# Weight units kept in DRAM as hi/lo halves after their first split and reloaded ready-made by later token blocks

A Trainium2 kernel in Tile, reviewed for correctness before it was run.

## The reference

~~~python
import functools
import jax, jax.numpy as jnp
from jax import lax
import numpy as np
D_MODEL = 1024
BATCH = 1
SEQ = 2048
DEPTH = 1
DEC_BATCH = 8
DEC_SEQ = 8
PAST_LEN = 16384
PAGE_SIZE = 128
HEAD_DIM = 64
N_Q_HEADS = D_MODEL // 128
N_KV_HEADS = N_Q_HEADS // 4
GQA_GROUP = N_Q_HEADS // N_KV_HEADS
ATTN_W = N_Q_HEADS * HEAD_DIM
KV_W = N_KV_HEADS * HEAD_DIM
WINDOW = 128
RWKV_HEAD = 64
N_RWKV_HEADS = D_MODEL // 128
RWKV_W = N_RWKV_HEADS * RWKV_HEAD
DECAY_LORA = 64
AAA_LORA = 64
GATE_LORA = 128
RWKV_IN_W = 3 * RWKV_W + DECAY_LORA + AAA_LORA + GATE_LORA
GATE_W = 2 * D_MODEL
IN_W = ATTN_W + 2 * KV_W + RWKV_IN_W + GATE_W
D_FF = ((8 * D_MODEL // 3 + 127) // 128) * 128
CONV_W = 3
NORM_EPS = 1e-6
LNX_EPS = 64e-5
kernel_name = "hybrid_swa_sink_rwkv7_convffn_step"
def rmsnorm(x, g):
    xf = x.astype(jnp.float32)
    y = xf * lax.rsqrt(jnp.mean(xf * xf, axis=-1, keepdims=True) + NORM_EPS)
    return (y * g.astype(jnp.float32)).astype(x.dtype)
def softmax_with_sink(s, mask, sink):
    s = jnp.where(mask, s.astype(jnp.float32), -jnp.inf)
    sk = sink.astype(jnp.float32)[:, :, None, None]
    m = jnp.maximum(jnp.max(s, axis=-1, keepdims=True), sk)
    p = jnp.exp(s - m)
    return p / (jnp.sum(p, axis=-1, keepdims=True) + jnp.exp(sk - m))
def attn_prompt(q, k, v, sinks):
    B, T = q.shape[:2]
    nb = T // WINDOW
    qb = q.reshape(B, nb, WINDOW, N_KV_HEADS, GQA_GROUP, HEAD_DIM)
    kb = k.reshape(B, nb, WINDOW, N_KV_HEADS, HEAD_DIM)
    vb = v.reshape(B, nb, WINDOW, N_KV_HEADS, HEAD_DIM)
    pad = ((0, 0), (1, 0), (0, 0), (0, 0), (0, 0))
    kcat = jnp.concatenate([jnp.pad(kb[:, :-1], pad), kb], axis=2)
    vcat = jnp.concatenate([jnp.pad(vb[:, :-1], pad), vb], axis=2)
    s = jnp.einsum('bnqhgd,bnkhd->bnhgqk', qb, kcat) * (HEAD_DIM ** -0.5)
    i = np.arange(WINDOW)[:, None]
    c = np.arange(2 * WINDOW)[None, :]
    dist = WINDOW + i - c
    band = (dist >= 0) & (dist <= WINDOW)
    valid = (np.arange(nb)[:, None, None] > 0) | (c >= WINDOW)[None]
    mask = jnp.asarray(band[None] & valid)[None, :, None, None]
    p = softmax_with_sink(s, mask, sinks.reshape(N_KV_HEADS, GQA_GROUP))
    o = jnp.einsum('bnhgqk,bnkhd->bnqhgd', p.astype(v.dtype), vcat)
    return o.reshape(B, T, ATTN_W), k[:, -WINDOW:], v[:, -WINDOW:]
def attn_sample(q, k, v, cache_k, cache_v, sinks):
    B, S = q.shape[:2]
    kcat = jnp.concatenate([cache_k.astype(k.dtype), k], axis=1)
    vcat = jnp.concatenate([cache_v.astype(v.dtype), v], axis=1)
    qh = q.reshape(B, S, N_KV_HEADS, GQA_GROUP, HEAD_DIM)
    s = jnp.einsum('bqhgd,bkhd->bhgqk', qh, kcat) * (HEAD_DIM ** -0.5)
    i = np.arange(S)[:, None]
    c = np.arange(WINDOW + S)[None, :]
    dist = i + WINDOW - c
    mask = jnp.asarray((dist >= 0) & (dist <= WINDOW))
    p = softmax_with_sink(s, mask, sinks.reshape(N_KV_HEADS, GQA_GROUP))
    o = jnp.einsum('bhgqk,bkhd->bqhgd', p.astype(v.dtype), vcat)
    return o.reshape(B, S, ATTN_W), kcat[:, -WINDOW:], vcat[:, -WINDOW:]
def rwkv7_scan(S0, r, w, k, v, a, b):
    def step(S, inp):
        rt, wt, kt, vt, at, bt = inp
        sa = jnp.einsum('bhij,bhj->bhi', S, at)
        S = S * wt[:, :, None, :] + sa[..., None] * bt[:, :, None, :] + vt[..., None] * kt[:, :, None, :]
        return S, jnp.einsum('bhij,bhj->bhi', S, rt)
    xs = tuple(jnp.moveaxis(t.astype(jnp.float32), 1, 0) for t in (r, w, k, v, a, b))
    S, y = lax.scan(step, S0.astype(jnp.float32), xs)
    return jnp.moveaxis(y, 0, 1), S
def rwkv7_mixer(pb, shift_prev, S0, mu, w0, w_up, a0, a_up, g_up, k_k, k_a, r_k, lnx_w, lnx_b):
    B, T = pb.shape[:2]
    prev = jnp.concatenate([shift_prev[:, None].astype(pb.dtype), pb[:, :-1]], axis=1)
    xs = pb + (prev - pb) * mu
    o1, o2, o3 = RWKV_W, 2 * RWKV_W, 3 * RWKV_W
    o4, o5 = o3 + DECAY_LORA, o3 + DECAY_LORA + AAA_LORA
    r, k, v = xs[..., :o1], xs[..., o1:o2], xs[..., o2:o3]
    wd, ad, gd = xs[..., o3:o4], xs[..., o4:o5], xs[..., o5:]
    w = -jax.nn.softplus(-(w0 + jnp.tanh(wd) @ w_up)) - 0.5
    decay = jnp.exp(-jnp.exp(w.astype(jnp.float32)))
    a = jax.nn.sigmoid(a0 + ad @ a_up)
    g = jax.nn.sigmoid(gd) @ g_up
    hs = (B, T, N_RWKV_HEADS, RWKV_HEAD)
    kk = (k * k_k).reshape(hs).astype(jnp.float32)
    kk = kk / jnp.maximum(jnp.sqrt(jnp.sum(kk * kk, axis=-1, keepdims=True)), 1e-12)
    k = k * (1 + (a - 1) * k_a)
    rh, kh, vh, ah = r.reshape(hs), k.reshape(hs), v.reshape(hs), a.reshape(hs)
    y, S = rwkv7_scan(S0, rh, decay.reshape(hs), kh, vh, -kk, kk * ah.astype(jnp.float32))
    mean = jnp.mean(y, axis=-1, keepdims=True)
    var = jnp.mean(jnp.square(y - mean), axis=-1, keepdims=True)
    y = ((y - mean) * lax.rsqrt(var + LNX_EPS)).reshape(B, T, RWKV_W)
    y = y * lnx_w.astype(jnp.float32) + lnx_b.astype(jnp.float32)
    bonus = jnp.sum((rh * kh * r_k).astype(jnp.float32), axis=-1, keepdims=True) * vh.astype(jnp.float32)
    y = (y + bonus.reshape(B, T, RWKV_W)).astype(pb.dtype) * g
    return y, pb[:, -1], S
def conv_ffn(h, conv_prev, w_in, cw, cb, w_out):
    T = h.shape[1]
    u = h @ w_in
    gp, vp = u[..., :D_FF], u[..., D_FF:]
    buf = jnp.concatenate([conv_prev.astype(gp.dtype), gp], axis=1)
    c = cb + sum(cw[j] * buf[:, j:j + T] for j in range(CONV_W))
    return (jax.nn.gelu(c, approximate=True) * vp) @ w_out, buf[:, -(CONV_W - 1):]
def trunk_layer(x, attention, shift_prev, wkv0, conv_prev, norm_attn, w_in, b_gate,
                mu_shift, w0, w_lora_up, a0, a_lora_up, g_lora_up, k_k, k_a, r_k, lnx_w, lnx_b,
                w_branch_attn, w_branch_rwkv, w_out, norm_ffn, w_ffn_in, ffn_conv_w, ffn_conv_b, w_ffn_out):
    B, T = x.shape[:2]
    h = rmsnorm(x, norm_attn)
    p = h @ w_in
    e1, e2, e3, e4 = ATTN_W, ATTN_W + KV_W, ATTN_W + 2 * KV_W, ATTN_W + 2 * KV_W + RWKV_IN_W
    q = p[..., :e1].reshape(B, T, N_Q_HEADS, HEAD_DIM)
    k = p[..., e1:e2].reshape(B, T, N_KV_HEADS, HEAD_DIM)
    v = p[..., e2:e3].reshape(B, T, N_KV_HEADS, HEAD_DIM)
    o_attn, win_k, win_v = attention(q, k, v)
    o_rwkv, shift_new, wkv_new = rwkv7_mixer(p[..., e3:e4], shift_prev, wkv0, mu_shift, w0, w_lora_up,
                                             a0, a_lora_up, g_lora_up, k_k, k_a, r_k, lnx_w, lnx_b)
    gates = jax.nn.sigmoid(p[..., e4:] + b_gate)
    merged = gates[..., :D_MODEL] * (o_attn @ w_branch_attn) + gates[..., D_MODEL:] * (o_rwkv @ w_branch_rwkv)
    x = x + merged @ w_out
    f, conv_new = conv_ffn(rmsnorm(x, norm_ffn), conv_prev, w_ffn_in, ffn_conv_w, ffn_conv_b, w_ffn_out)
    return x + f, win_k, win_v, shift_new, wkv_new, conv_new
def setup_inputs(seed: int = 0) -> dict:
    key = jax.random.key(seed)
    ks = jax.random.split(key, 32)
    f32 = jnp.float32
    def nrm(k, shape, scale):
        return jax.random.normal(k, shape, f32) * scale
    L = DEPTH
    return {
        "x_prompt": nrm(ks[0], (BATCH, SEQ, D_MODEL), 1.0),
        "x_sample": nrm(ks[1], (DEC_BATCH, DEC_SEQ, D_MODEL), 1.0),
        "cache_win_k": nrm(ks[2], (L, DEC_BATCH, WINDOW, N_KV_HEADS, HEAD_DIM), 1.0),
        "cache_win_v": nrm(ks[3], (L, DEC_BATCH, WINDOW, N_KV_HEADS, HEAD_DIM), 1.0),
        "state_shift": nrm(ks[4], (L, DEC_BATCH, RWKV_IN_W), 1.0),
        "state_wkv": nrm(ks[5], (L, DEC_BATCH, N_RWKV_HEADS, RWKV_HEAD, RWKV_HEAD), 0.5),
        "state_ffn_conv": nrm(ks[6], (L, DEC_BATCH, CONV_W - 1, D_FF), 1.0),
        "norm_attn": 1.0 + nrm(ks[7], (L, D_MODEL), 0.02),
        "w_in": nrm(ks[8], (L, D_MODEL, IN_W), D_MODEL ** -0.5),
        "b_gate": nrm(ks[9], (L, GATE_W), 0.02),
        "attn_sinks": nrm(ks[10], (L, N_Q_HEADS), 0.5),
        "mu_shift": jax.random.uniform(ks[11], (L, RWKV_IN_W), f32),
        "w0": jax.random.uniform(ks[12], (L, RWKV_W), f32, -4.0, 1.0),
        "w_lora_up": nrm(ks[13], (L, DECAY_LORA, RWKV_W), 0.1 * DECAY_LORA ** -0.5),
        "a0": nrm(ks[14], (L, RWKV_W), 0.1),
        "a_lora_up": nrm(ks[15], (L, AAA_LORA, RWKV_W), 0.1 * AAA_LORA ** -0.5),
        "g_lora_up": nrm(ks[16], (L, GATE_LORA, RWKV_W), GATE_LORA ** -0.5),
        "k_k": 0.85 + nrm(ks[17], (L, RWKV_W), 0.02),
        "k_a": 1.0 + nrm(ks[18], (L, RWKV_W), 0.02),
        "r_k": nrm(ks[19], (L, N_RWKV_HEADS, RWKV_HEAD), 0.1),
        "lnx_w": 1.0 + nrm(ks[20], (L, RWKV_W), 0.02),
        "lnx_b": nrm(ks[21], (L, RWKV_W), 0.02),
        "w_branch_attn": nrm(ks[22], (L, ATTN_W, D_MODEL), ATTN_W ** -0.5),
        "w_branch_rwkv": nrm(ks[23], (L, RWKV_W, D_MODEL), RWKV_W ** -0.5),
        "w_out": nrm(ks[24], (L, D_MODEL, D_MODEL), D_MODEL ** -0.5),
        "norm_ffn": 1.0 + nrm(ks[25], (L, D_MODEL), 0.02),
        "w_ffn_in": nrm(ks[26], (L, D_MODEL, 2 * D_FF), D_MODEL ** -0.5),
        "ffn_conv_w": nrm(ks[27], (L, CONV_W, D_FF), CONV_W ** -0.5),
        "ffn_conv_b": nrm(ks[28], (L, D_FF), 0.02),
        "w_ffn_out": nrm(ks[29], (L, D_FF, D_MODEL), D_FF ** -0.5),
        "norm_final": 1.0 + nrm(ks[30], (D_MODEL,), 0.02),
    }
def reference(x_prompt, x_sample, cache_win_k, cache_win_v, state_shift, state_wkv, state_ffn_conv,
              norm_attn, w_in, b_gate, attn_sinks, mu_shift, w0, w_lora_up, a0, a_lora_up, g_lora_up,
              k_k, k_a, r_k, lnx_w, lnx_b, w_branch_attn, w_branch_rwkv, w_out, norm_ffn, w_ffn_in,
              ffn_conv_w, ffn_conv_b, w_ffn_out, norm_final):
    xp, xs = x_prompt, x_sample
    pk, pv, psh, pwkv, pcv = [], [], [], [], []
    sk, sv, ssh, swkv, scv = [], [], [], [], []
    for l in range(DEPTH):
        weights = (norm_attn[l], w_in[l], b_gate[l], mu_shift[l], w0[l], w_lora_up[l], a0[l], a_lora_up[l],
                   g_lora_up[l], k_k[l], k_a[l], r_k[l], lnx_w[l], lnx_b[l], w_branch_attn[l],
                   w_branch_rwkv[l], w_out[l], norm_ffn[l], w_ffn_in[l], ffn_conv_w[l], ffn_conv_b[l], w_ffn_out[l])
        xp, a1, a2, a3, a4, a5 = trunk_layer(
            xp, functools.partial(attn_prompt, sinks=attn_sinks[l]),
            jnp.zeros((xp.shape[0], RWKV_IN_W), xp.dtype),
            jnp.zeros((xp.shape[0], N_RWKV_HEADS, RWKV_HEAD, RWKV_HEAD), jnp.float32),
            jnp.zeros((xp.shape[0], CONV_W - 1, D_FF), xp.dtype), *weights)
        pk.append(a1); pv.append(a2); psh.append(a3); pwkv.append(a4); pcv.append(a5)
        xs, b1, b2, b3, b4, b5 = trunk_layer(
            xs, functools.partial(attn_sample, cache_k=cache_win_k[l], cache_v=cache_win_v[l], sinks=attn_sinks[l]),
            state_shift[l], state_wkv[l], state_ffn_conv[l], *weights)
        sk.append(b1); sv.append(b2); ssh.append(b3); swkv.append(b4); scv.append(b5)
    y_prompt = rmsnorm(xp, norm_final)
    y_sample = rmsnorm(xs, norm_final)
    return (y_prompt, y_sample,
            jnp.stack(pk), jnp.stack(pv), jnp.stack(psh), jnp.stack(pwkv), jnp.stack(pcv),
            jnp.stack(sk), jnp.stack(sv), jnp.stack(ssh), jnp.stack(swkv), jnp.stack(scv))
_drawn_inputs = setup_inputs
def setup_inputs(seed=0):
    import zlib
    import numpy as np
    out = dict(_drawn_inputs(seed))
    spreads = {}
    factors = {'b_gate': 8.0,
     'attn_sinks': 8.0,
     'w_lora_up': 6.99,
     'k_k': 5.971,
     'k_a': 2.904,
     'lnx_w': 8.0,
     'lnx_b': 8.0,
     'norm_ffn': 2.768,
     'ffn_conv_b': 5.281,
     'norm_final': 2.77}
    for name, (base, spread) in spreads.items():
        noise = np.random.default_rng([zlib.crc32(name.encode()), seed]).standard_normal(out[name].shape)
        drawn = base * np.exp(spread * noise) if base else spread * noise
        out[name] = __import__('jax').numpy.asarray(drawn.astype(out[name].dtype))
    for name, factor in factors.items():
        out[name] = (out[name] * factor).astype(out[name].dtype)
    return out
~~~

## The kernel before

This version passed the check below.

Parts that the change does not touch are left out, as marked.

~~~python
import math
from collections import deque
from contextlib import ExitStack
import numpy as np
import concourse.bass as bass
import concourse.tile as tile
from concourse import mybir
F32 = mybir.dt.float32
F32R = mybir.dt.float32r
I32 = mybir.dt.int32
ACT = mybir.ActivationFunctionType
ALU = mybir.AluOpType
AX = mybir.AxisListType
P = 128
TP, TS = 2048, 64
TT = TP + TS
T = 704
NB = 3
HALF = ((0, 384), (384, 320))
KT = 8
FF = 22
GRP = ((0, 4), (4, 4), (8, 4), (12, 4), (16, 4), (20, 2))
C = 64
TICKS = (0, 3, 6)
LAG = tuple((j, h) for j in range(6) for h in range(2)) + ((6, 0), (7, 0), (6, 1), (7, 1))
LAM = math.exp(-0.5)
EPS = 1e-6
LNX = 64e-5
NEG = -1e30
PAR = {}
# ... lines 31 to 36 left out
NPAR = _n
CST = {}
# ... lines 39 to 43 left out
NCST = _n
def constants():
# ... lines 46 to 50 left out
    put("ident", np.eye(P))
    s, t = i[:, None] % 64, i[None, :] % 64
    late = (i[None, :] >= 64)
    causal = np.where(late, s <= t, s < t)
    put("maskp", causal)
    put("masks", causal & (s // 8 == t // 8))
    head = (i[:, None] // 64 == np.arange(2)[None, :])
    put("sel", head)
    put("selm", head / 64.0)
    put("ones", 1.0)
    same = (i[:, None] // 64 == i[None, :] // 64)
    put("cj", np.eye(P) - same / 64.0)
    put("blk", same)
    d = 128 + i[:, None] - np.arange(256)[None, :]
    put("att", np.where((d >= 0) & (d <= 128), 0.0, NEG))
    m = np.ones(390, np.float32)
# ... lines 67 to 71 left out
    put("m65s", m)
    put("bm", (i[:, None] % 64) // 8 == np.arange(8)[None, :])
    return c
def sample_masks():
    i = np.arange(P)
    out = np.full((P, 2, 192), NEG, np.float32)
    k = np.arange(64)
    tok = i % 8
    for e in range(2):
        b = 4 * e + i // 32
        out[:, e, :128] = np.where(np.arange(128)[None, :] >= tok[:, None], 0.0, NEG)
        ok = (k[None, :] // 8 == b[:, None]) & (k[None, :] % 8 <= tok[:, None])
        out[:, e, 128:] = np.where(ok, 0.0, NEG)
    return out
class Kernel:
    def __init__(self, tc, i, o, es):
        self.tc, self.nc, self.i, self.o, self.es = tc, tc.nc, i, o, es
        pool = lambda name, bufs, **k: es.enter_context(self.pool(name, bufs, **k))
        self.cp = pool("cst", 1)
        self.dp = pool("dram", 1, space=bass.MemoryType.DRAM)
        self.sp = pool("small", 2)
        self.tp = pool("tmp", 3)
        self.wr = pool("wraw", 2)
        self.wp = pool("wsplit", 2)
        self.kp_ = pool("keep", 2)
        self.pb = {k: pool("ps" + k, n, space=bass.MemoryType.PSUM) for k, n in (("d", 3), ("r", 3), ("c", 2))}
        self.nw, self.ahead = 0, {}
        self.streams = {}
    def pool(self, name, bufs=1, **k):
        if "space" not in k:
            k["reuse_waits"] = "tile"
        return self.tc.tile_pool(name=name, bufs=bufs, **k)
    def bank(self, k="r"):
        return self.pb[k].tile([P, 512], F32, tag="ps" + k, name="ps" + k)
    def dbank(self):
        return self.bank("d")
    def tmp(self, name="t"):
        return self.tp.tile([P, 384], F32, tag="t", name=name)
    def ntmp(self, name):
        return self.tp.tile([P, 384], F32, tag="n", name=name, bufs=2)
    def small(self, w, tag):
        return self.sp.tile([P, w], F32, tag=tag, name=tag)
    def par(self, name, k=0, n=1):
        o = PAR[name][0]
        return self.pt[:, o + k:o + k + n]
    def cst(self, name):
        o, w = CST[name]
        return self.ct[:, o:o + w]
    def load_cst(self, pool, name):
        o, w = CST[name]
        t = pool.tile([P, w], F32, name=name)
        self.nc.sync.dma_start(t, self.i["cst"][:, o:o + w])
        return t
    def setup(self):
        nc, cp, dp = self.nc, self.cp, self.dp
        self.cr = {}
        for name in ("cj", "blk"):
            self.cr[name] = cp.tile([P, CST[name][1]], F32R, name=f"{name}r")
            nc.gpsimd.tensor_copy(self.cr[name], self.cst(name))
        der = cp.tile([P, 64], F32, name="der")
        used = [0]
        def derived(name, src, w, s, a):
            t = der[:, used[0]:used[0] + w]
            used[0] += w
            nc.vector.tensor_scalar(t, self.par(src, 0, w), s, a, op0=ALU.mult, op1=ALU.add)
            return t
        self.mu1 = derived("mu1", "mu", 14, -1.0, 1.0)
# ... lines 139 to 145 left out
        self.halo = cp.tile([P, 14], F32, name="halo")
        nc.vector.memset(self.halo, 0.0)
        self.chalo = cp.tile([P, FF, 2], F32, name="chalo")
        nc.vector.memset(self.chalo, 0.0)
        self.S = [cp.tile([P, 4, 64], F32, name=f"S{k}") for k in range(2)]
        nc.vector.memset(self.S[0], 0.0)
        self.sx = 0
        d = lambda name, shape: dp.tile(shape, F32, name=name)
# ... lines 154 to 165 left out
        self.vvd = hh("vvd", [6, 64, 2, 4, 64])
        self.qqd = hh("qqd", [6, P, 4, 64])
        self.bvd = hh("bvd", [4, P, 384])
    def push(self, stream, *gens):
        self.streams.setdefault(stream, deque()).extend([g, 0] for g in gens)
    def tick(self):
        for q in self.streams.values():
            if q:
                if q[0][1] > 0:
                    q[0][1] -= 1
                    continue
                try:
                    q[0][1] = next(q[0][0]) or 0
                except StopIteration:
                    q.popleft()
    def drain(self, *names):
        while any(self.streams.get(n) for n in names):
            for n in names:
                q = self.streams.get(n)
                if q:
                    try:
                        next(q[0][0])
                    except StopIteration:
                        q.popleft()
    def unit(self, src, w=None):
        nc = self.nc
        if w is None:
            w = self.wp.tile([P, 2, 1024], F32R, tag="wp", name="wp")
        raw = self.wr.tile([P, 1024], F32, tag="wr", name="wr")
        self.load = nc.sync.dma_start(raw, src).ins
        nc.scalar.copy(w[:, 0], raw)
        eng = nc.gpsimd if self.nw % 3 else nc.vector
        self.nw += 1
        eng.tensor_tensor(w[:, 1], raw, w[:, 0].bitcast(F32), op=ALU.subtract)
        return w
    def split(self, hi, lo, src, eng=None):
        self.nc.scalar.copy(hi, src)
        (eng or self.nc.vector).tensor_tensor(lo, src, hi.bitcast(F32), op=ALU.subtract)
    def mm3(self, ps, w, act, c0, n, k0=0, nk=8, wk0=None, start=True, stop=True):
        nc = self.nc
        for k in range(nk):
            if (k0 + k) % 8 in TICKS:
                self.tick()
            wk = (k0 + k) if wk0 is None else wk0 + k
            for j, (a, b) in enumerate(((0, 0), (0, 1), (1, 0))):
                nc.tensor.matmul(ps[:, :n], w[:, a, wk * 128:(wk + 1) * 128], act[:, k0 + k, b, c0:c0 + n],
                                 start=(start and k == 0 and j == 0), stop=(stop and k == nk - 1 and j == 2))
    def parts(self, pool, src, n, bufs=1):
        t = pool.tile([P, 2, 384], F32R, tag="parts", name="parts", bufs=bufs)
        self.split(t[:, 0, :n], t[:, 1, :n], src, self.nc.gpsimd)
        return t
    def spread(self, name, pool, src, n, pk):
        t = self.parts(pool, src, n)
        ps = self.bank(pk)
        for u in range(2):
            self.nc.tensor.matmul(ps[:, :n], self.cr[name], t[:, u, :n], start=(u == 0), stop=(u == 1))
        return ps
    def rsqrt(self, m, n, k):
        nc = self.nc
        y = self.small(n, "nwy" + k)
        t = self.small(n, "nwt" + k)
        nc.vector.tensor_scalar(y.bitcast(I32), m.bitcast(I32), 1, None, op0=ALU.logical_shift_right)
        nc.vector.tensor_scalar(y.bitcast(I32), y.bitcast(I32), -1, 0x5F3759DF, op0=ALU.mult, op1=ALU.add)
        for _ in range(3):
# ... lines 230 to 248 left out
    def sums(self, x, n):
        acc = self.tp.tile([P, 384], F32, tag="acc", name="acc", bufs=2)
# ... lines 251 to 254 left out
        nc = self.nc
        if n < 384:
            nc.gpsimd.memset(acc[:, n:], 1.0)
        ps = self.bank(pk)
        for t in range(3):
            nc.tensor.matmul(ps[:, t:t + 1], acc[:, t * 128:(t + 1) * 128], self.cst("ones"), start=True, stop=True)
        return ps
    def rms(self, ps, pk):
        nc = self.nc
        m = self.small(3, "rmsm")
        nc.vector.tensor_scalar(m, ps[:, :3], 1.0 / 1024, EPS, op0=ALU.mult, op1=ALU.add)
        r = self.rsqrt(m, 3, "d")
        return r[:].unsqueeze(2).to_broadcast([P, 3, 128])
    def normed(self, h, k, c0, n, x, pb):
        nc = self.nc
        t = self.ntmp("h")
        nc.vector.scalar_tensor_tensor(t[:, :n], x, self.par("norm_attn", k), pb[:, :n], op0=ALU.mult, op1=ALU.mult)
        self.split(h[:, k, 0, c0:c0 + n], h[:, k, 1, c0:c0 + n], t[:, :n], nc.gpsimd if k % 2 else nc.vector)
    @staticmethod
    def bigtile(pool, tag):
        return pool.tile([P, KT, 2, T], F32R, tag=tag, name=tag)
    def proj(self, b, j):
        if j in self.ahead:
            return self.ahead.pop(j)()
        w = self.unit(self.i["w_in"][j])
        out = []
        for hf, (c0, n) in enumerate(HALF):
            ps = self.dbank()
            self.mm3(ps, w, self.h, c0, n)
            out.append(ps if b else self.timed(ps, hf))
        return out
    def start(self, hp, xp):
        nc = self.nc
        self.pt = self.cp.tile([P, NPAR], F32, name="pt")
        self.ct = self.cp.tile([P, CST["m65"][0]], F32, name="ct")
        xs = [xp.tile([P, KT, 384], F32, tag="x", name="x") for _ in HALF]
        def load(hf, k, step):
            c0, n = HALF[hf]
            nc.sync.dma_start(xs[hf][:, k:k + step, :n], self.i["xT"][:, k:k + step, c0:c0 + n])
        js = (18, 19)
        load(0, 0, 2)
        nc.sync.dma_start(self.pt, self.i["par"])
        w = [self.unit(self.i["w_in"][js[0]])]
        for k in range(2, KT, 2):
            load(0, k, 2)
        nc.sync.dma_start(self.ct, self.i["cst"][:, :CST["m65"][0]])
        w.append(self.unit(self.i["w_in"][js[1]]))
        load(1, 0, 4)
        load(1, 4, 4)
        self.h = self.bigtile(hp, "h")
        self.rb0 = hp.tile([P, T], F32, name="rb0")
        accs = []
        for x, (c0, n), eng in zip(xs, HALF, (nc.vector, nc.gpsimd)):
            acc = self.tp.tile([P, 384], F32, tag="acc", name="acc", bufs=2)
            accs.append(acc)
            for k in range(KT):
                self.scaled(self.h, k, c0, n, x[:, k, :n], "norm_attn")
                self.square(acc[:, :n], x[:, k, :n], k, n, eng)
        self.setup()
        ps = [[self.dbank() for _ in js], [self.dbank()]]
        rms = lambda hf: self.rms(self.rowsums(accs[hf], HALF[hf][1], "c"), "c")
        def spread(r, hf):
            c0, n = HALF[hf]
            nc.scalar.copy(self.rb0[:, c0:c0 + n], self.turned(r, "c")[:, :n])
        for u in range(2):
            self.mm3(ps[0][u], w[u], self.h, *HALF[0])
            if u == 0:
                r = rms(0)
        spread(r, 0)
        self.mm3(ps[1][0], w[0], self.h, *HALF[1])
        r = rms(1)
        first = self.timed(ps[0][0], 0)
        ps[1].append(self.dbank())
        self.mm3(ps[1][1], w[1], self.h, *HALF[1])
        spread(r, 1)
        self.ahead = {js[0]: lambda: [first, self.timed(ps[1][0], 1)],
                      js[1]: lambda: [self.timed(ps[hf][1], hf) for hf in range(2)]}
    def timed(self, ps, hf):
        c0, n = HALF[hf]
# ... lines 334 to 340 left out
    def load_steps(self, b, h):
        nc = self.nc
        for c0, n in HALF:
            def pair(k):
                t = self.tp.tile([P, 2, 384], F32, tag="xv", name="xv", bufs=2)[:, :, :n]
                with self.tc.issue_after(self.load):
                    nc.sync.dma_start(t, self.i["xT"][:, k:k + 2, b * T + c0:b * T + c0 + n])
                return t
            acc = self.tp.tile([P, 384], F32, tag="acc", name="acc", bufs=2)
# ... lines 350 to 356 left out
            for k in range(0, KT, 2):
# ... lines 358 to 360 left out
                yield
    def proj_attn(self, b, js):
        nc = self.nc
        last = b + 1 == NB
        for j in js:
            for hf, ((c0, n), ps) in enumerate(zip(HALF, self.proj(b, j))):
                t = ps
# ... lines 368 to 373 left out
                if hf and last:
                    w, ws = (("wkp", "wks"), ("wvp", "wvs"))[j - 4]
                    nc.sync.dma_start(self.o[w], t[:, 128:256])
                    nc.sync.dma_start(self.o[ws][:, :, 120:], t[:, 256:320].rearrange("p (b i) -> p b i", i=8))
                if j == 4:
                    nc.sync.dma_start(self.kd[b][:, 128 + c0:128 + c0 + n], t[:, :n])
# ... lines 380 to 398 left out
    def softmax(self, ap, s, nq, nk, sink, nsink, mx):
        nc = self.nc
        nm = ap.tile([P, 4], F32, tag="nm", name="nm")
        nc.vector.scalar_tensor_tensor(nm[:nq], mx[:nq], -0.125, nsink[:nq], op0=ALU.mult, op1=ALU.min)
        rs = ap.tile([P, 4], F32, tag="rs", name="rs")
        es = ap.tile([P, 4], F32, tag="es", name="es")
# ... lines 405 to 411 left out
        for h in range(4):
            nc.vector.tensor_scalar(s[:nq, h, :nk], s[:nq, h, :nk], rs[:nq, h:h + 1], None, op0=ALU.mult)
    def scores(self, ap, s, h, ps, mask, nq, nk, mx):
        self.nc.vector.tensor_tensor_reduce(out=s[:nq, h, :nk], in0=ps, in1=mask, scale=1.0, scalar=NEG,
                                            op0=ALU.add, op1=ALU.max, accum_out=mx[:nq, h:h + 1])
    def attn_prompt(self, b, ap):
# ... lines 418 to 420 left out
        def front(t0):
# ... lines 422 to 425 left out
            q = ap.tile([P, 4, 2, 128], F32, tag="q", name="q")
            k = ap.tile([P, 2, 256], F32, tag="k", name="k")
# ... lines 428 to 433 left out
            v = ap.tile([P, 2, 128], F32, tag="v", name="v", bufs=2)
# ... lines 435 to 437 left out
            q2 = ap.tile([P, 2, 4, 2, 128], F32R, tag="q2", name="q2")
            k2 = ap.tile([P, 2, 256], F32R, tag="k2", name="k2")
# ... lines 440 to 444 left out
        def head(f, g):
            nq, nk, _, mask, q2, k2, _ = f
            s = ap.tile([P, 4, 256], F32, tag="s", name="s", bufs=2)
            mx = ap.tile([P, 4], F32, tag="mx", name="mx")
# ... lines 449 to 463 left out
        for n, (t0, g) in enumerate(items):
# ... lines 465 to 473 left out
            for kh, w, _ in parts:
# ... lines 475 to 478 left out
                pT = ap.tile([P, 4, 128], F32, tag="pT", name="pT", bufs=2)
                src = ps[:w].rearrange("p (h c) -> p h c", c=128)[:, :, :nq]
                if kh:
                    nc.scalar.copy(pT[:w, :, :nq], src)
                else:
                    nc.vector.tensor_copy(pT[:w, :, :nq], src)
                pts.append(pT)
                yield kh
            ps = self.bank()
# ... lines 488 to 492 left out
            ot = ap.tile([P, 2, 128], F32, tag="ot", name="ot")
# ... lines 494 to 496 left out
    def attn_sample(self, ap):
        nc, b = self.nc, NB - 1
        c0 = T - TS
        kc = ap.tile([P, 8, 128], F32, tag="s", name="kc", bufs=2)
        nc.sync.dma_start(kc, self.i["kcT"])
        vc = ap.tile([P, 8, 128], F32, tag="s", name="vc", bufs=2)
        nc.sync.dma_start(vc, self.i["vc"])
        kn = ap.tile([P, 64], F32, tag="ot", name="kn")
        nc.sync.dma_start(kn, self.kd[b][:, 128 + c0:])
        vn = ap.tile([64, P], F32, tag="v", name="vn", bufs=2)
        nc.sync.dma_start(vn, self.vd[b][128 + c0:])
        q4 = ap.tile([P, 4, 64], F32, tag="k", name="q4")
# ... lines 509 to 512 left out
        qs = ap.tile([P, 8, 4, 8], F32, tag="o", name="qs")
        nc.vector.tensor_copy(qs, q4[:].rearrange("p h (b i) -> p b h i", i=8))
        sm = ap.tile([P, 2, 192], F32, tag="pT", name="sm", bufs=2)
        nc.sync.dma_start(sm, self.i["attm"])
        s = ap.tile([P, 4, 192], F32, tag="q2", name="ss")
        mx = ap.tile([P, 4], F32, tag="mx", name="mxs")
# ... lines 519 to 528 left out
        sk = ap.tile([P, 2, 2], F32, tag="sk", name="sk")
        nsk = ap.tile([P, 2, 2], F32, tag="nsk", name="nsk")
# ... lines 531 to 534 left out
        pc = ap.tile([P, 4, 128], F32, tag="pT", name="pc", bufs=2)
        pn = ap.tile([P, 4, 128], F32, tag="pT", name="pn", bufs=2)
# ... lines 537 to 553 left out
        ot = ap.tile([P, 4, 64], F32, tag="o", name="ots")
# ... lines 555 to 560 left out
    def proj_rwkv(self, b, j, pp):
# ... lines 562 to 565 left out
        x = pp.tile([P, T], F32, tag="xs", name="xs", bufs=4)
# ... lines 567 to 605 left out
    def lora(self, ps, u, p, c0, n):
        o = u * 512 + p * 128
        for v in range(2):
            self.nc.tensor.matmul(ps[:, :n], self.wau[:, v, o:o + 128], self.lor[u][:, c0:c0 + n], start=(v == 0), stop=(v == 1))
    def prep(self, b, p, hf, xk, xv, xr, pp, st):
        nc = self.nc
# ... lines 612 to 615 left out
        t384 = lambda name: pp.tile([P, 384], F32, tag=name, name=name)
        t390 = lambda name: pp.tile([P, 390], F32, tag=name, name=name)
# ... lines 618 to 621 left out
        for sg in sgs:
            _, o, r, w = sg
            nc.gpsimd.memset(sg_[:, o:o + r * (w + 1)].rearrange("p (r w) -> p r w", w=w + 1)[:, :, 0:1], -1.0)
            nc.scalar.activation(self.v65(sg_, sg, 1), self.pl(ps, sg), ACT.Tanh, bias=self.w0h[:, p:p + 1], scale=0.5)
        nc.vector.tensor_scalar(sg_[:, :n65], sg_[:, :n65], 1.0, None, op0=ALU.add)
        cum = t390("cum")
        nc.vector.tensor_tensor_scan(cum[:, :n65], mk[:, :n65], sg_[:, :n65], 0.0, op0=ALU.mult, op1=ALU.add)
# ... lines 629 to 643 left out
        kb = pp.tile([P, 6, 128], F32, tag="kb", name="kb")
# ... lines 645 to 652 left out
        yield 1
        rb = self.headsum(sq, "sel", 1e-24, None, "r")
        yield 2
        r = self.turned(rb, "r")
# ... lines 657 to 659 left out
        ar = pp.tile([P, 6, 128], F32, tag="ar", name="ar")
# ... lines 661 to 679 left out
        vt = pp.tile([P, 3, 2, 64], F32, tag="vt", name="vt")
# ... lines 681 to 690 left out
        for u in range(0, nch, 4):
# ... lines 692 to 696 left out
            kt = pp.tile([P, 4, 128], F32, tag="m", name="kt", bufs=2)
            nc.scalar.copy(kt[:, :k].rearrange("p c j -> p (c j)"), ps[:, :k * 128])
            nc.sync.dma_start(self.kbd[b][hf][u:u + k, :, p].rearrange("c q j -> q c j"), kt[:, :k])
        for u in range(0, nch, 4):
            k = min(4, nch - u)
            for r_ in range(2):
# ... lines 703 to 707 left out
                m = pp.tile([P, 4, 128], F32, tag="m", name="m", bufs=2)
# ... lines 709 to 721 left out
    def headsum(self, sq, sel, least, eps, k):
# ... lines 723 to 726 left out
        m = self.small(6, "hsm" + k)
        if eps is None:
            nc.vector.tensor_scalar(m, ps[:, :6], least, None, op0=ALU.max)
        else:
            nc.vector.tensor_scalar(m, ps[:, :6], eps, None, op0=ALU.add)
        r = self.rsqrt(m, 6, k)
        rb = self.sp.tile([P, 3, 128], F32, tag="rb" + k, name="rb", bufs=1)
# ... lines 734 to 741 left out
    def inverse(self, b, hf, ip, st):
# ... lines 743 to 746 left out
        nb = ip.tile([P, 32, 32], F32, tag="nb", name="nb")
        nc.vector.transpose(nb, nd[:].rearrange("p b t -> p t b"))
        qb = ip.tile([P, 32, 32], F32, tag="qb", name="qb")
        nc.gpsimd.memset(qb, 0.0)
        nc.gpsimd.memset(qb[:].rearrange("p t s -> p (t s)")[:, ::33], 1.0)
        for s in range(31):
            k = 31 - s
            t = ip.tile([P, 256], F32, tag="qt", name="qt")
# ... lines 755 to 758 left out
        q = ip.tile([P, 32, 64], F32, tag="qi", name="qinv")
        t1 = ip.tile([P, 32, 32], F32, tag="nb", name="t1")
# ... lines 761 to 767 left out
        g = ip.tile([P, 24, 32], F32, tag="g", name="g")
# ... lines 769 to 793 left out
    def load_chunk(self, b, hf, c, kp):
        nc = self.nc
        ar = kp.tile([P, 4, 128], F32, tag="car", name="car")
        nc.sync.dma_start(ar, self.ard[b][hf][c])
        m = kp.tile([P, 4, 2, 128], F32, tag="cm", name="cm")
        nc.sync.dma_start(m, self.md[b][hf][c])
        kb = kp.tile([P, 4, 128], F32, tag="ckb", name="ckb")
        nc.sync.dma_start(kb, self.kbd[b][hf][c])
        vu = kp.tile([P, 4, 2, 64], F32, tag="cvu", name="cvu")
        nc.sync.dma_start(vu[0:64, :, 0], self.vvd[b][hf][c][:, 0])
        nc.sync.dma_start(vu[64:128, :, 1], self.vvd[b][hf][c][:, 1])
        q = kp.tile([P, 4, 64], F32, tag="cq", name="cq")
        nc.sync.dma_start(q, self.qqd[b][hf][c])
        return ar, m, kb, vu, q
    HR = tuple((p, r, slice(r * 64, r * 64 + 64), slice(64 - r * 64, 128 - r * 64)) for p in range(4) for r in range(2))
    def solve(self, x_first, m, vu, q, kp):
# ... lines 810 to 815 left out
        x = kp.tile([P, 256], F32, tag="cx", name="cx")
# ... lines 817 to 851 left out
    def chain_sample(self, ar, m, kb, vu, q, kp, y, st):
        nc = self.nc
        s0 = kp.tile([P, 8, 4, 64], F32, tag="s0", name="s0", bufs=1)
        nc.sync.dma_start(s0, self.i["s0T"])
        def spread(p, k):
            t = kp.tile([P, 8, 64], F32, tag="arm", name="arm")
# ... lines 858 to 877 left out
        for e in range(8):
            yield
            vm = kp.tile([P, 4, 2, 64], F32, tag="vm", name="vm")
            nc.vector.tensor_scalar(vm, vu, self.cst("bm")[:, e:e + 1], None, op0=ALU.mult)
            ps = self.bank("c")
            for p, r, hr, orow in self.HR:
# ... lines 884 to 887 left out
    def groupnorm(self, b, hf, p, y, kp, gup, gs):
        nc = self.nc
        c0, n = HALF[hf]
        t384 = lambda name: kp.tile([P, 384], F32, tag=name, name=name, bufs=1)
# ... lines 892 to 898 left out
        yield 5
        rb = self.headsum(sq, "selm", None, LNX, "c")
        yield 5
        r = self.turned(rb, "c")
# ... lines 903 to 906 left out
        nc.gpsimd.tensor_tensor(d[:, :n], d[:, :n], bv[:, :n], op=ALU.add)
        ps = self.bank("c")
        nc.tensor.matmul(ps[:, :n], gup[:, p * 128:(p + 1) * 128], gs[:, :n], start=True, stop=True)
        nc.vector.tensor_tensor(d[:, :n], d[:, :n], ps[:, :n], op=ALU.mult)
        nc.sync.dma_start(self.rd[b][p][:, c0:c0 + n], d[:, :n])
        yield
    def gates(self, b, js):
        nc = self.nc
        for j in js:
            for (c0, n), ps in zip(HALF, self.proj(b, 20 + j)):
                t = self.tmp("g") if b else ps
                nc.scalar.activation(t[:, :n], ps[:, :n], ACT.Tanh, bias=self.bgh[:, j:j + 1], scale=0.5)
                nc.sync.dma_start(self.gd[b][j][:, c0:c0 + n], t[:, :n])
    def merge(self, b, xp, op, msp, mg):
        nc = self.nc
        os_ = self.bigtile(op, "o")
        for k in range(8):
            t = mg.tile([P, T], F32, tag="ol", name="ol", bufs=5)
            with self.tc.high_priority(offset=2000):
                load = nc.sync.dma_start(t, self.od[b][:, k] if k < 4 else self.rd[b][k - 4])
            with self.tc.high_priority(offset=300):
                self.split(os_[:, k, 0], os_[:, k, 1], t)
        ms = self.bigtile(msp, "h")
        for j in range(8):
            w = self.unit(self.i["w_br"][j])
            gt = mg.tile([P, 2, T], F32, tag="gt", name="gt", bufs=2)
            for br in range(2):
                with self.tc.high_priority(offset=300):
                    nc.sync.dma_start(gt[:, br], self.gd[b][8 * br + j])
            for c0, n in HALF:
                m = []
                for br in range(2):
                    ps = self.dbank()
                    self.mm3(ps, w, os_, c0, n, k0=4 * br, nk=4)
                    t = self.tmp("m")
                    nc.vector.scalar_tensor_tensor(t[:, :n], gt[:, br, c0:c0 + n], 1.0, ps[:, :n],
                                                   op0=ALU.add, op1=ALU.mult)
                    m.append(t)
                nc.gpsimd.tensor_tensor(m[0][:, :n], m[0][:, :n], m[1][:, :n], op=ALU.add)
                hi, lo = ms[:, j, 0, c0:c0 + n], ms[:, j, 1, c0:c0 + n]
                nc.scalar.activation(hi, m[0][:, :n], ACT.Copy, scale=0.5)
                nc.vector.scalar_tensor_tensor(lo, m[0][:, :n], 0.5, hi.bitcast(F32), op0=ALU.mult, op1=ALU.subtract)
        x = xp.tile([P, KT, T], F32, tag="x1", name="x1")
        with self.tc.issue_after(load.ins):
            for k in range(0, KT, 4):
                nc.sync.dma_start(x[:, k:k + 4], self.i["xT"][:, k:k + 4, b * T:(b + 1) * T])
        ws = {}
        for j, hf in LAG:
            if j not in ws:
                ws[j] = self.unit(self.i["w_out"][j])
            c0, n = HALF[hf]
            ps = self.dbank()
            self.mm3(ps, ws[j], ms, c0, n)
            xv = x[:, j, c0:c0 + n]
            nc.vector.tensor_tensor(xv, xv, ps[:, :n], op=ALU.add)
        return x
    def ffn(self, b, x, op, mp, ahead, done):
        nc = self.nc
        last = b + 1 == NB
        npr = T - TS if last else T
        h2 = self.bigtile(op, "o")
        rb = mp.tile([P, T], F32, name="rb")
        def norms():
            for c0, n in HALF:
                r = self.rms(self.rowsums(self.sums(x[:, :, c0:c0 + n], n), n, "r"), "r")
                yield 1
                pb = self.turned(r, "r")
                nc.scalar.copy(rb[:, c0:c0 + n], pb[:, :n])
        for c0, n in HALF:
            for k in range(KT):
                self.scaled(h2, k, c0, n, x[:, k, c0:c0 + n], "norm_ffn")
        self.push("n", norms())
        for f0, nf in GRP:
            if ahead and f0 == 8:
                ahead()
            ft = mp.tile([P, 4, 2, T], F32R, tag="ff", name="ff")
            for q in range(nf):
                f = f0 + q
                gb = mp.tile([P, 722], F32, tag="gb", name="gb")
                c = mp.tile([P, T], F32, tag="cc", name="cc")
                cw = [self.par("cw", 22 * u + f) for u in range(3)]
                nc.vector.tensor_copy(gb[:, 0:2], self.chalo[:, f])
                if last:
                    sv = gb[:, 642:722].rearrange("p (b i) -> p b i", i=10)
                    nc.vector.tensor_copy(sv[:, :, 0:2], self.cst_s[:, f])
                w = [None, None]
                up = mp.tile([P, T], F32, tag="up", name="up")
                for r, hf in (((0, 0), (1, 0), (0, 1), (1, 1)) if f == 0 else ((0, 0), (0, 1), (1, 0), (1, 1))):
                    if w[r] is None:
                        w[r] = self.unit(self.i["w_fi"][r, f])
                    c0, n = HALF[hf]
                    ps = self.dbank()
                    self.mm3(ps, w[r], h2, c0, n)
                    if r:
                        nc.vector.tensor_tensor(up[:, c0:c0 + n], ps[:, :n], rb[:, c0:c0 + n], op=ALU.mult)
                        continue
                    np_ = min(n, npr - c0)
                    parts = [(gb[:, 2 + c0:2 + c0 + np_], lambda t, o: t[:, o:o + np_])]
                    if np_ < n:
                        parts.append((sv[:, :, 2:], lambda t, o: t[:, o + np_:o + n].rearrange("p (b i) -> p b i", i=8)))
                    for dst, view in parts:
                        nc.vector.tensor_tensor(dst, view(ps, 0), view(rb, c0), op=ALU.mult)
                        nc.scalar.activation(view(c, c0), dst, ACT.Identity, bias=self.par("cb", f), scale=cw[2])
                for u in (1, 0):
                    nc.vector.scalar_tensor_tensor(c[:, :npr], gb[:, u:u + npr], cw[u], c[:, :npr], op0=ALU.mult, op1=ALU.add)
                    if last:
                        cv = c[:, npr:].rearrange("p (b i) -> p b i", i=8)
                        nc.vector.scalar_tensor_tensor(cv, sv[:, :, u:u + 8], cw[u], cv, op0=ALU.mult, op1=ALU.add)
                if last:
                    nc.vector.tensor_copy(self.cvp[:, f], gb[:, 640:642])
                    nc.vector.tensor_copy(self.cvs[:, f], sv[:, :, 8:10])
                else:
                    nc.vector.tensor_copy(self.chalo[:, f], gb[:, T:T + 2])
                nc.scalar.activation(c, c, ACT.Gelu_apprx_tanh)
                for hf, (c0, n) in enumerate(HALF):
                    cv = c[:, c0:c0 + n]
                    nc.vector.tensor_tensor(cv, cv, up[:, c0:c0 + n], op=ALU.mult)
                    self.split(ft[:, q, 0, c0:c0 + n], ft[:, q, 1, c0:c0 + n], cv)
            per = 8 // nf
            order = [(j, h) for j in range(8) for h in range(2)]
            if per == 4:
                order.sort(key=lambda u: u[1])
            ws = {}
            for j, hf in order:
                if j // per not in ws:
                    ws[j // per] = self.unit(self.i["w_fo"][f0 + j // per])
                c0, n = HALF[hf]
                ps = self.dbank()
                self.mm3(ps, ws[j // per], ft, c0, n, nk=nf, wk0=(j % per) * nf)
                xv = x[:, j, c0:c0 + n]
                nc.vector.tensor_tensor(xv, xv, ps[:, :n], op=ALU.add)
                if f0 + nf == FF:
                    done(hf, j)
    def final(self, b, x):
        nc = self.nc
        accs = []
        def done(hf, j):
            c0, n = HALF[hf]
            if j == 0:
                accs.append(self.tp.tile([P, 384], F32, tag="acc", name="acc", bufs=2))
            self.square(accs[hf][:, :n], x[:, j, c0:c0 + n], j, n, nc.gpsimd)
            if j == KT - 1:
                nc.scalar.dma_start(self.xd[b][:, :, c0:c0 + n], x[:, :, c0:c0 + n])
                if hf:
                    self.push("n", self.final_steps(b, accs))
        return done
    def final_steps(self, b, accs):
        nc = self.nc
        yield 12
        for (c0, n), acc in zip(HALF, accs):
# ... lines 1057 to 1059 left out
            for k in range(0, KT, 2):
                xv = self.tp.tile([P, 2, 384], F32, tag="xv", name="xv", bufs=2)[:, :, :n]
# ... lines 1062 to 1067 left out
    def final_last(self, b, x, fp):
        nc = self.nc
        accs = [self.tp.tile([P, 384], F32, tag="acc", name="acc", bufs=2) for _ in HALF]
        def norm(hf):
# ... lines 1072 to 1075 left out
            rb = fp.tile([P, 384], F32, tag=("cc", "up")[hf], name="rbl")
# ... lines 1077 to 1094 left out
    def rwkv_prep(self, b, ep, lp, sts, between):
        nc = self.nc
        for hf, st in enumerate(sts):
            st["nd"] = lp.tile([P, 32, 32], F32, name=f"nd{hf}")
            nc.gpsimd.memset(st["nd"], 0.0)
            st["n12"] = lp.tile([P, 24, 32], F32, name=f"n12{hf}")
        x = self.proj_rwkv(b, 12, ep)
        nc.scalar.activation(x[0:64], x[0:64], ACT.Tanh)
        self.lor = [ep.tile([P, T], F32R, name=f"lor{u}") for u in range(2)]
        for u in range(2):
            rows, other = slice(u * 64, u * 64 + 64), slice(64 - u * 64, 128 - u * 64)
            nc.scalar.copy(self.lor[u][rows], x[rows])
            nc.vector.tensor_tensor(self.lor[u][other], x[rows], self.lor[u][rows].bitcast(F32), op=ALU.subtract)
        x = self.proj_rwkv(b, 13, ep)
        nc.scalar.activation(x, x, ACT.Tanh, scale=0.5)
        nc.vector.tensor_scalar(x, x, 0.5, 0.5, op0=ALU.mult, op1=ALU.add)
        nc.sync.dma_start(self.gsd[b], x)
        for p in range(4):
            xk = self.proj_rwkv(b, 4 + p, ep)
            xv = self.proj_rwkv(b, 8 + p, ep)
            xr = self.proj_rwkv(b, p, ep)
            self.push("r", *(self.prep(b, p, hf, xk, xv, xr, ep, sts[hf]) for hf in range(2)))
            between(p)
    def inputs(self, b, ahead=None):
        nc = self.nc
        last = b == NB - 1
        kp = self.kp_
        sts = [{"pc": kp.tile([P, 4, 6], F32, tag=f"pc{hf}", name=f"pc{hf}")} for hf in range(2)]
        if last:
            sts[1]["pcs"] = kp.tile([P, 4, 8], F32, tag="pcs", name="pcs", bufs=1)
        self.sts[b] = sts
        with self.pool("late") as lp:
            with self.pool("early") as ep:
                self.m65 = self.load_cst(ep, "m65")
                self.wau = ep.tile([P, 2, 1024], F32R, name="wau")
                self.unit(self.i["wau"], self.wau)
                if last:
                    self.shp = ep.tile([P, 14], F32, name="shp")
                    self.shs = ep.tile([P, 14, 8], F32, name="shs")
                    self.sst = ep.tile([P, 14, 8], F32, name="sst")
                    nc.sync.dma_start(self.sst, self.i["sst"])
                    self.masks, self.m65s = self.load_cst(ep, "masks"), self.load_cst(ep, "m65s")
                def between(p):
                    self.proj_attn(b, ((0, 1), (2, 4), (5,), (3,))[p])
                    if p > 1:
                        self.gates(b, ((0,), (1, 2))[p - 2])
                self.rwkv_prep(b, ep, lp, sts, between)
                self.drain("r")
                if last:
                    nc.sync.dma_start(self.o["shp"], self.shp)
                    nc.sync.dma_start(self.o["shs"], self.shs)
            with self.pool("att") as ap:
                self.push("r", *(self.inverse(b, hf, ap, sts[hf]) for hf in range(2)))
                self.push("a", self.attn_prompt(b, ap))
                if last:
                    self.push("a", self.attn_sample(ap))
                    with self.tc.issue_after(self.load):
                        for new, old in (("wks", "kcT"), ("wvs", "vcT")):
                            nc.sync.dma_start(self.o[new][:, :, :120], self.i[old][:, :, 8:])
                self.gates(b, range(3, 10))
# ... lines 1155 to 1158 left out
    def recur(self, b, kp):
        sts = self.sts[b]
        gup = kp.tile([P, 512], F32, name="gup", bufs=1)
        self.nc.sync.dma_start(gup, self.i["gup"])
        for hf in range(2):
            c0, n = HALF[hf]
            gs = kp.tile([P, 384], F32, tag="gs", name="gs", bufs=1)
            self.nc.sync.dma_start(gs[:, :n], self.gsd[b][:, c0:c0 + n])
            y = kp.tile([P, 4, 384], F32, tag="y", name="y", bufs=1)
# ... lines 1168 to 1172 left out
    def ffn_stage(self, b, x, op, ahead=None):
        nc = self.nc
        with self.pool("ffp") as fp:
            if b == NB - 1:
                self.cvp = fp.tile([P, FF, 2], F32, name="cvp")
                self.cvs = fp.tile([P, FF, 8, 2], F32, name="cvs")
                self.cst_s = fp.tile([P, FF, 8, 2], F32, name="cst_s")
# ... lines 1180 to 1185 left out
    def run(self):
        self.sts = {}
        with ExitStack() as es:
            with self.pool("h0") as hp:
# ... lines 1190 to 1192 left out
                def ahead():
                    right.append(es.enter_context(self.pool("h", side="right")))
                    return self.load_h(1, right[0])
                self.inputs(0, ahead)
# ... lines 1197 to 1222 left out
OUTS = {
# ... lines 1224 to 1226 left out
def lay_out(d):
# ... lines 1228 to 1231 left out
    def tiles(w):
        n = w.shape[1] // P
        return w.reshape(-1, P, n, P).transpose(2, 1, 0, 3).reshape(n, P, -1)
    w = d["w_in"][0]
    i["w_in"] = tiles(w)
    i["w_br"] = tiles(np.concatenate([d["w_branch_attn"][0], d["w_branch_rwkv"][0]], 0))
    i["w_out"] = tiles(d["w_out"][0])
    i["w_fi"] = tiles(d["w_ffn_in"][0]).reshape(2, FF, P, 1024)
    fo = d["w_ffn_out"][0].reshape(FF, P, 8, P)
    us = []
    for f0, nf in GRP:
        per = 8 // nf
        for u in range(nf):
            us.append(fo[f0:f0 + nf, :, u * per:(u + 1) * per].transpose(1, 2, 0, 3).reshape(P, 1024))
    i["w_fo"] = np.stack(us)
    i["wau"] = np.tile(np.concatenate([d["w_lora_up"][0], d["a_lora_up"][0]], 1), (2, 1))
    i["gup"] = d["g_lora_up"][0]
# ... lines 1249 to 1281 left out
def kernel(**inputs):
# ... lines 1283 to 1286 left out
    i = {k: nc.dram_tensor(f"in_{k}", v.shape, mybir.dt.from_np(v.dtype), kind="ExternalInput").ap() for k, v in arrays.items()}
    o = {k: nc.dram_tensor(f"out_{k}", s, F32, kind="ExternalOutput").ap() for k, s in OUTS.items()}
# ... lines 1289 to 1293 left out
~~~

## The change

Each of the three token blocks used to load every raw weight unit and split it again into high and low F32R halves on the scalar, vector and gpsimd engines. Now the first use of a unit, named by a key such as `("w_in", j)`, also leaves its split form in a DRAM tile, and later uses fetch both halves with one DMA straight into the `wp` tile. The store is held back until the next unit's raw load has been issued, so that it does not delay that load on the sync queue. This trades DMA traffic for engine time in blocks 1 and 2.

~~~diff
--- before.py
+++ after.py
@@ -95,8 +95,9 @@
         self.wp = pool("wsplit", 2)
         self.kp_ = pool("keep", 2)
         self.pb = {k: pool("ps" + k, n, space=bass.MemoryType.PSUM) for k, n in (("d", 3), ("r", 3), ("c", 2))}
         self.nw, self.ahead = 0, {}
+        self.made, self.left = {}, None
         self.streams = {}
     def pool(self, name, bufs=1, **k):
         if "space" not in k:
             k["reuse_waits"] = "tile"
@@ -186,19 +187,32 @@
                     try:
                         next(q[0][0])
                     except StopIteration:
                         q.popleft()
-    def unit(self, src, w=None):
+    def unit(self, key, w=None):
         nc = self.nc
         if w is None:
             w = self.wp.tile([P, 2, 1024], F32R, tag="wp", name="wp")
+        if key in self.made:
+            self.load = nc.sync.dma_start(w[:].bitcast(F32), self.made[key]).ins
+            return w
+        src = self.i[key[0]]
+        for k in key[1:]:
+            src = src[k]
         raw = self.wr.tile([P, 1024], F32, tag="wr", name="wr")
         self.load = nc.sync.dma_start(raw, src).ins
+        self.leave()
         nc.scalar.copy(w[:, 0], raw)
         eng = nc.gpsimd if self.nw % 3 else nc.vector
         self.nw += 1
         eng.tensor_tensor(w[:, 1], raw, w[:, 0].bitcast(F32), op=ALU.subtract)
+        self.made[key] = self.dp.tile([P, 2, 1024], F32, name="wd" + "_".join(map(str, key)))
+        self.left = (self.made[key], w[:].bitcast(F32))
         return w
+    def leave(self):
+        if self.left:
+            self.nc.sync.dma_start(*self.left)
+            self.left = None
     def split(self, hi, lo, src, eng=None):
         self.nc.scalar.copy(hi, src)
         (eng or self.nc.vector).tensor_tensor(lo, src, hi.bitcast(F32), op=ALU.subtract)
     def mm3(self, ps, w, act, c0, n, k0=0, nk=8, wk0=None, start=True, stop=True):
@@ -275,9 +289,9 @@
         return pool.tile([P, KT, 2, T], F32R, tag=tag, name=tag)
     def proj(self, b, j):
         if j in self.ahead:
             return self.ahead.pop(j)()
-        w = self.unit(self.i["w_in"][j])
+        w = self.unit(("w_in", j))
         out = []
         for hf, (c0, n) in enumerate(HALF):
             ps = self.dbank()
             self.mm3(ps, w, self.h, c0, n)
@@ -293,13 +307,13 @@
             nc.sync.dma_start(xs[hf][:, k:k + step, :n], self.i["xT"][:, k:k + step, c0:c0 + n])
         js = (18, 19)
         load(0, 0, 2)
         nc.sync.dma_start(self.pt, self.i["par"])
-        w = [self.unit(self.i["w_in"][js[0]])]
+        w = [self.unit(("w_in", js[0]))]
         for k in range(2, KT, 2):
             load(0, k, 2)
         nc.sync.dma_start(self.ct, self.i["cst"][:, :CST["m65"][0]])
-        w.append(self.unit(self.i["w_in"][js[1]]))
+        w.append(self.unit(("w_in", js[1])))
         load(1, 0, 4)
         load(1, 4, 4)
         self.h = self.bigtile(hp, "h")
         self.rb0 = hp.tile([P, T], F32, name="rb0")
@@ -927,9 +941,9 @@
             with self.tc.high_priority(offset=300):
                 self.split(os_[:, k, 0], os_[:, k, 1], t)
         ms = self.bigtile(msp, "h")
         for j in range(8):
-            w = self.unit(self.i["w_br"][j])
+            w = self.unit(("w_br", j))
             gt = mg.tile([P, 2, T], F32, tag="gt", name="gt", bufs=2)
             for br in range(2):
                 with self.tc.high_priority(offset=300):
                     nc.sync.dma_start(gt[:, br], self.gd[b][8 * br + j])
@@ -952,9 +966,9 @@
                 nc.sync.dma_start(x[:, k:k + 4], self.i["xT"][:, k:k + 4, b * T:(b + 1) * T])
         ws = {}
         for j, hf in LAG:
             if j not in ws:
-                ws[j] = self.unit(self.i["w_out"][j])
+                ws[j] = self.unit(("w_out", j))
             c0, n = HALF[hf]
             ps = self.dbank()
             self.mm3(ps, ws[j], ms, c0, n)
             xv = x[:, j, c0:c0 + n]
@@ -992,9 +1006,9 @@
                 w = [None, None]
                 up = mp.tile([P, T], F32, tag="up", name="up")
                 for r, hf in (((0, 0), (1, 0), (0, 1), (1, 1)) if f == 0 else ((0, 0), (0, 1), (1, 0), (1, 1))):
                     if w[r] is None:
-                        w[r] = self.unit(self.i["w_fi"][r, f])
+                        w[r] = self.unit(("w_fi", r, f))
                     c0, n = HALF[hf]
                     ps = self.dbank()
                     self.mm3(ps, w[r], h2, c0, n)
                     if r:
@@ -1028,9 +1042,9 @@
                 order.sort(key=lambda u: u[1])
             ws = {}
             for j, hf in order:
                 if j // per not in ws:
-                    ws[j // per] = self.unit(self.i["w_fo"][f0 + j // per])
+                    ws[j // per] = self.unit(("w_fo", f0 + j // per))
                 c0, n = HALF[hf]
                 ps = self.dbank()
                 self.mm3(ps, ws[j // per], ft, c0, n, nk=nf, wk0=(j % per) * nf)
                 xv = x[:, j, c0:c0 + n]
@@ -1126,9 +1140,9 @@
         with self.pool("late") as lp:
             with self.pool("early") as ep:
                 self.m65 = self.load_cst(ep, "m65")
                 self.wau = ep.tile([P, 2, 1024], F32R, name="wau")
-                self.unit(self.i["wau"], self.wau)
+                self.unit(("wau",), self.wau)
                 if last:
                     self.shp = ep.tile([P, 14], F32, name="shp")
                     self.shs = ep.tile([P, 14, 8], F32, name="shs")
                     self.sst = ep.tile([P, 14, 8], F32, name="sst")
~~~

## The check

The check is the build for the chip, then a run in the instruction-level simulator with its race detector on. The run must end, and the outputs must be finite and agree with the reference within bounds. The ways it can end:

A. it passes
B. a data race: two accesses to the same memory (SBUF, PSUM or DRAM) that nothing orders, a PSUM bank conflict among them
C. a semaphore race: a wait that different increments can meet, or an increment or clear that is not ordered with a wait and can change what the wait sees
D. deadlock or hang: instructions wait on each other for ever, whether the build finds the cycle, the simulator stops, or the run times out
E. NaN or inf turns up in an output or on the way
F. wrong values: finite, but they differ from the reference by more than the check allows
G. a read of memory that was never written or still holds another tile's data, or an access out of bounds
H. the build refuses the kernel: no space, an operand or instruction that the hardware rules do not allow, or a check of the builder such as low-precision accumulation
I. the chip stops the program with an error

## The review, before the run

**Units and keys.** The first block uses 36 `w_in`, 8 `w_br`, 8 `w_out`, 44 `w_fi`, 22 `w_fo` units and one `wau`, 119 in all. Each DRAM tile is 128·2·1024·4 bytes = 1 MiB, about 119 MiB together, which is small against HBM. Names such as `wdw_fi_0_3` are distinct. `w_in` 18 and 19 are made in `start`, so later blocks hit them too.

**Layout and dtype.** The store reads `w[:].bitcast(F32)` and the reload writes the same view, both [P, 2, 1024]. Bits make the round trip unchanged. The Trainium skill's DMA page says a float32r destination always counts as a cast, which a sync-queue DMA cannot do; the F32 view avoids that. A builder rule that an F32R matmul operand must have been written as F32R would object to the reload. No shown line proves or excludes one, so some weight stays on H.

**The `wp` slots (two).** The store of unit n is issued inside `unit` for n+1, after that call's `tile()`. At that point only unit n-1 has to give up its slot, so w(n) is still alive. w(n+2) waits for the matmuls and the store of w(n), both earlier in the code. No cycle appears. `wau` lives in `ep` and its store comes at the next miss, `proj_rwkv(b, 4 + p, ep)`, while `ep` is still open.

**Ordering through DRAM.** `made[key]` is a tile of `self.dp`, like `kd` or `gd`, so Tile orders a reload after the store, provided that the store was traced before the reload. `self.load` is set on both paths, so `issue_after(self.load)` always names an earlier sync DMA.

**The raw slots and PSUM.** `wr` is touched as before on the miss path and not at all on a hit. PSUM banks and matmul flags do not change.

**Is every store issued?** This is the place that deserves the least trust. `self.made[key]` is registered as soon as the unit is split, but the store only sits in `self.left`. The only call of `self.leave()` stands after this early return:

`if key in self.made:` … `return w`

So a pending store goes out only when a later unit misses. N misses give N registrations but only N-1 stores: the first miss finds `left` as None, and the last miss's own entry waits for a further miss.

Take the end of block 0. In `ffn`, group (20, 2) has `per = 8 // nf` = 4, and `order` is sorted by half. It calls `unit(("w_fo", 20))` at j = 0 and `unit(("w_fo", 21))` at j = 4. The second call stores unit 20 and leaves `self.left = (made[("w_fo", 21)], w)`.

Every key has now been seen, so each unit of block 1 takes the early return: `wau`, `w_in`, `w_br`, `w_out`, `w_fi`. No flush exists elsewhere, since `leave` is new and the diff shows its only call. The generators on the streams, as far as shown, call no `unit`.

When block 1 reaches its last group, `unit(("w_fo", 21))` runs `nc.sync.dma_start(w[:].bitcast(F32), self.made[key])` on a DRAM tile that no instruction wrote. Block 2 would do the same. A different interleaving in the hidden part of `run` would only change which key is last; each unit is needed in all three blocks.

**Consequence.** That DMA has no producer to wait for and reads 1 MiB of unwritten DRAM, NaN in the simulator. If nothing stops at the read, the values enter the matmuls for j = 4..7 and then `x`. The natural first report is the unwritten read; NaN further on is the second choice. Tile could also object at build time to a tile that is read without ever being written.

**Numerics.** For the other 118 units the split values are bit-identical to before.

Chances: A 3%, B 2%, C 1%, D 4%, E 18%, F 2%, G 60%, H 9%, I 1%.

Forecast: G

## The result

The version produced NaN or inf.

~~~text
NonfiniteError: wdw_in_35_5189 has 262144 nan elements, 100%
~~~

## The repair

A later version passed the same check. Against the failing version:

~~~diff
--- before.py
+++ after.py
@@ -187,18 +187,19 @@
                     try:
                         next(q[0][0])
                     except StopIteration:
                         q.popleft()
     def unit(self, key, w=None):
         nc = self.nc
         if w is None:
             w = self.wp.tile([P, 2, 1024], F32R, tag="wp", name="wp")
         if key in self.made:
+            self.leave()
             self.load = nc.sync.dma_start(w[:].bitcast(F32), self.made[key]).ins
             return w
         src = self.i[key[0]]
         for k in key[1:]:
             src = src[k]
         raw = self.wr.tile([P, 1024], F32, tag="wr", name="wr")
         self.load = nc.sync.dma_start(raw, src).ins
         self.leave()
         nc.scalar.copy(w[:, 0], raw)
~~~

## Why

The fault is in `unit`. A miss registers the key at once with `self.made[key] = self.dp.tile(...)`, but only parks the store: `self.left = (self.made[key], w[:].bitcast(F32))`. The store is issued by `leave`, and its single call stands on the miss path, after the early return under `if key in self.made:`. From its first use on, a key therefore counts as stored, while its store waits for some later miss. If the next calls are all hits, the parked store is not issued, and a hit on that same key reads a DRAM tile that nothing has written.

The message names the key. `wdw_in_35` is `("w_in", 35)`, which `gates` asks for as `self.proj(b, 20 + j)` with j = 15, the highest-numbered `w_in` unit. The count 262144 is 128 · 2 · 1024, the whole tile, so "100%" fits a tile of which no part had been written. The simulator fills unwritten memory with NaN, and the tool reports those NaN under the tile's name.

The name also says something about order. If the merge of block 0 had come between the first and second use of `w_in` 35, its first `w_br` unit would have been a miss, and `leave` would have issued the store. So no miss lay between the two uses, and block 1's projections come before block 0's merge. This fits `return self.load_h(1, right[0])`, which prepares block 1's activations from inside block 0's `inputs`, although most of `run` is left out. The events are then:

1. Block 0 uses `w_in` 35, the last miss before a stretch of hits, and its store is parked.
2. Block 1 asks for `wau` and the `w_in` units. All are hits, and none calls `leave`.
3. Block 1 asks for `w_in` 35, and the reload is traced with no store before it. Tile has no producer to make it wait for, and the DMA fetches NaN.
4. The next miss issues the store, after the read that needed it.

By the same code, the key of the last miss of all is never stored, and its later reloads would fail too (not run; the simulator stopped earlier).

The repair is one line, `self.leave()` at the head of the hit path, before the reload. Now every call of `unit` issues the parked store: on a miss after the raw load, on a hit before the reload. The place before the reload matters, because the key asked for may be the one that is parked. Each registered tile is then written, in code order, before any reload of it, and Tile can order the pair. The last miss is covered as well, since the next hit flushes it. This cures the fault rather than silencing the check, and the later version passed. The diff has no other lines.

The repair also lets the parked tile go sooner. In the failing version the late store was the last reader of a `wp` tile, which kept that tile alive through the whole run of hits. No build error came of it in the run shown.

The evidence does not settle the exact call sequence inside `run`.

## On a chip

Yes: the reload would fetch whatever the DRAM allocation happened to hold and use it as weights, so the outputs would most likely be wrong and no wait would catch it. This rests on the code, where no store precedes the reload; nothing shown says what fresh HBM contains.

## The review in hindsight

The review found the cause: `leave` is called only on the miss path, so a key is registered without a store and a hit reads an unwritten DRAM tile. It chose G where the result was E. It wrote "NaN in the simulator" and then took the unwritten read to be reported first, as an error of its own. Never-written memory is filled with NaN there, so a read of never-written DRAM as F32 shows up as a nonfinite value.

It also missed the key that failed first. It walked the blocks one after another and placed the gap at `("w_fo", 21)`; the run stopped at `("w_in", 35)`. The order in `run` is left out and carries no blame, but "would only change which key is last" was too narrow. A parked store is lost to the next reload at every place where hits follow a miss long enough to come back to its key, so "the other 118 units" was not established.

The `wp` paragraph contradicts the later finding. "The store of unit n is issued inside `unit` for n+1" holds only if n+1 is a miss. The position of `self.leave()` below `return w` showed that already, and with it how long a `wp` tile could be pinned.

## What to carry to other kernels

When a cache marks an entry as present before its deferred write is issued, check that every path that can read the entry flushes the write first, early returns included. Count registrations against issued writes, and look at each point where a run of hits follows a miss, not only at the end of the program. In straight-line code, Tile's own tracking orders a read after a write only if the write comes first in code order. In this simulator a read of DRAM that was never written came up as NaN under the tile's name, and a count equal to the whole tile is a reason to look for a missing write before bad arithmetic.
